# A change to a kernel

A Trainium2 kernel in raw Bass. Each change is traced through the code before it is run; then its result is given, and at the end why.

## The inputs

From the reference program:

~~~python
D_MODEL = 1024
BATCH = 1
SEQ = 512
DEPTH = 2
HGRN_HEADS = 4
HGRN_KEY = 128
HGRN_VAL = 128
HGRN_KW = HGRN_HEADS * HGRN_KEY
HGRN_VW = HGRN_HEADS * HGRN_VAL
HGRN_CHUNK = 64
POOL_WINDOWS = (2, 4, 8, 16)
POOL_GROUP = 128
POOL_WIDTH = POOL_GROUP * len(POOL_WINDOWS)
FOX_HEADS = 16
FOX_HEAD_DIM = 64
FOX_WIDTH = FOX_HEADS * FOX_HEAD_DIM
FOX_BLOCK = 128
EVEN_IN = 2 * HGRN_KW + 2 * HGRN_VW + 2 * POOL_WIDTH
EVEN_MIX = HGRN_VW + POOL_WIDTH
ODD_IN = 4 * FOX_WIDTH + FOX_HEADS
N_EVEN = (DEPTH + 1) // 2
N_ODD = DEPTH // 2
EPS = 1e-6
N_MIXERS = 3
CHUNK = 64
D_FF = 2816
LN_EPS = 1e-5
NORM_EPS = 1e-6
DN_ALPHA = (2 * DEPTH) ** 0.25
DN_BETA = (8 * DEPTH) ** -0.25
GLA_HEADS = 4
GLA_DK = D_MODEL // (2 * GLA_HEADS)
GLA_DV = D_MODEL // GLA_HEADS
GLA_KEY = GLA_HEADS * GLA_DK
GLA_VAL = GLA_HEADS * GLA_DV
GLA_RANK = 16
GLA_TAU = 16.0
GLA_SPLITS = (GLA_KEY, GLA_KEY, GLA_VAL, GLA_VAL, GLA_RANK)
RET_HEADS = 4
RET_DK = D_MODEL // RET_HEADS
ROPE_BASE = 10000.0
def setup_inputs(seed=0):
    out = dict(first_inputs(seed))
    for name, value in second_inputs(seed + 1).items():
        if name != "x":
            out[name + "_2"] = value
    return out
def setup_inputs(seed=0):
    import zlib
    import numpy as np
    out = dict(_drawn_inputs(seed))
    spreads = {}
    factors = {'hgrn_lb': 6.727,
     'hgrn_onorm_g': 6.816,
     'pool_scale': 7.462,
     'fox_qnorm_g': 8.0,
     'fox_knorm_g': 8.0,
     'gla_b_gate_2': 6.227,
     'gla_norm_g_2': 8.0,
     'ret_norm_g_2': 8.0}
    for name, (base, spread) in spreads.items():
        noise = np.random.default_rng([zlib.crc32(name.encode()), seed]).standard_normal(out[name].shape)
        drawn = base * np.exp(spread * noise) if base else spread * noise
        out[name] = __import__('jax').numpy.asarray(drawn.astype(out[name].dtype))
    for name, factor in factors.items():
        out[name] = (out[name] * factor).astype(out[name].dtype)
    return out
~~~

## The kernel

This version passes the check below. Parts that the changes do not touch are left out, as marked.

~~~python
from collections import defaultdict
from contextlib import ExitStack, contextmanager
import numpy as np
import concourse.bass as bass
from concourse import mybir
F32 = mybir.dt.float32
F32R = mybir.dt.float32r
I32 = mybir.dt.int32
ALU = mybir.AluOpType
ACT = mybir.ActivationFunctionType
AX = mybir.AxisListType.X
P = 128
T = 512
NT = T // P
D = 1024
KD = D // P
# ... lines 17 to 21 left out
DH = 64
# ... lines 23 to 26 left out
CREDIT = 512
LEVELS = (1, 2, 4, 8, 16, 32, 64)
def _columns():
    at, out = 0, {}
# ... lines 31 to 36 left out
COLS, NCOLS = _columns()
# ... lines 38 to 76 left out
    def wait(self, *tokens):
        for t in tokens:
            if isinstance(t, str):
                self.k.wait_noted(self, t)
            elif isinstance(t, (list, tuple)):
                self.wait(*t)
            elif t is not None:
                self.k.wait_token(self, t)
# ... lines 85 to 87 left out
        self.loop, self.progs, self.noted, self.found = None, [], {}, {}
# ... lines 89 to 144 left out
        per = {p.name: p.n - self.start[p.name] for p in self.k.progs}
# ... lines 146 to 153 left out
class Weights:
    def __init__(self, k, raw, hi, lo):
        self.k, self.raw, self.hi, self.lo = k, raw, hi, lo
# ... lines 157 to 171 left out
    def load(self, s, halves):
# ... lines 173 to 175 left out
        for dst, src in halves:
            sp.dma_start(dst, src).then_inc(self.loaded[s], 16)
    def convert(self, s, gate=None):
        self.n["convert"][s] += 1
        k, nc = self.k, self.k.nc
        if gate is None:
            nc.scalar.wait_ge(self.loaded[s], self.number("convert", s, k=32))
        else:
            nc.gpsimd.wait_ge(self.loaded[s], self.number("convert", s, k=32))
            po = k.prog("pool")
            po.wait("gate")
            raw = self.raw[:, s, :].rearrange("p (c n) -> p c n", n=D)
            ins = nc.gpsimd.tensor_tensor(raw, raw, gate.unsqueeze(1).broadcast_to((P, 2, D)), ALU.mult)
            ins.then_inc(po.sem, 1)
            po.n += 1
            k.prog("act").wait(Token(po, po.n, k.loop))
        k.prog("act").wait(f"used{s}")
        nc.scalar.activation(self.hi[:, s, :], self.raw[:, s, :], ACT.Copy).then_inc(self.rounded[s], 1)
        nc.vector.wait_ge(self.rounded[s], self.number("convert", s))
        nc.vector.tensor_tensor(self.lo[:, s, :], self.raw[:, s, :], self.hi[:, s, :].bitcast(F32),
                                ALU.subtract).then_inc(self.split[s], 1)
    def use(self, s):
        self.n["use"][s] += 1
        self.k.nc.tensor.wait_ge(self.split[s], self.number("use", s, plus=1))
# ... lines 200 to 204 left out
def emit(nc, ctx, k, a):
    def sb(name, shape, dt=F32, c=ctx):
        return c.enter_context(nc.sbuf_tensor(name, shape, dt))
    psum = ctx.enter_context(nc.psum_tensor("psum", [P, 8, T], F32))
    bank = [psum[:, b, :] for b in range(8)]
# ... lines 210 to 214 left out
    consts = sb("consts", [P, NCOLS])
# ... lines 216 to 220 left out
    val = sb("val", [P, 4, T])
    stat = sb("stat", [P, NT, 24])
    def const(name, lo=0, n=None):
        at, size = COLS[name]
        return consts[:, at + lo:at + lo + (size - lo if n is None else n)]
    ident, ones = const("ident"), const("ones")
    PE = Progress(k, "pe", nc.tensor, credit=CREDIT)
    SC = Progress(k, "act", nc.scalar, credit=CREDIT)
    VE = Progress(k, "dve", nc.vector, credit=CREDIT)
    PO = Progress(k, "pool", nc.gpsimd, credit=CREDIT)
    SP = Progress(k, "sp", nc.sync)
    for e in (PE, SC, VE, PO):
        e.eng.sem_inc(e.sem, CREDIT)
    W = k.weights = Weights(k, w_raw, w_hi, w_lo)
    def do(e, ins, note=None):
        ins.then_inc(e.sem, e.inc)
        e.n += e.inc
        t = Token(e, e.n, k.loop)
        if note:
            k.noted[note] = [t]
        return t
    def note(name, *tokens):
        k.noted[name] = [t for t in tokens if t is not None]
    queues = {}
    def dma(name, out, in_, eng=None):
        if name not in queues:
            queues[name] = Progress(k, "dma_" + name, eng or nc.gpsimd, inc=16)
        q = queues[name]
        return do(q, q.eng.dma_start(out, in_))
    def act(out, in_, func, *waits, **kw):
        SC.wait(*waits)
        return do(SC, nc.scalar.activation(out, in_, func, **kw))
    def tt(out, x, y, op, *waits, e=VE):
        e.wait(*waits)
        return do(e, e.eng.tensor_tensor(out, x, y, op))
    def ts(out, x, s1, s2, op0, op1, *waits, e=VE):
        e.wait(*waits)
        if s2 is None:
            return do(e, e.eng.tensor_scalar(out, x, s1, None, op0))
        return do(e, e.eng.tensor_scalar(out, x, s1, s2, op0, op1))
    def stt(out, x, s, y, op0, op1, *waits):
        VE.wait(*waits)
        return do(VE, nc.vector.scalar_tensor_tensor(out, x, s, y, op0, op1))
    def recip(out, x, *waits):
        VE.wait(*waits)
        return do(VE, nc.vector.reciprocal(out, x))
    def enter_scratch():
        for e in (SC, VE, PO):
            e.wait("scratch")
    def wait_apart(*tokens):
        VE.wait(*tokens, "spare")
        do(VE, nc.vector.memset(spare[:], 0.0), "spare")
    mult, add, sub = ALU.mult, ALU.add, ALU.subtract
# ... lines 274 to 277 left out
    def project(s, c, b, last=True):
        PE.wait(f"bank{b}", "h7")
        for kk in range(KD):
            w = slice(kk * 256 + c * P, kk * 256 + (c + 1) * P)
            ins = three(bank[b][:], w_hi[:, s, w], w_lo[:, s, w], h_hi[:, kk, :], h_lo[:, kk, :],
# ... lines 283 to 286 left out
    def project_steps(s, b0, b1):
        PE.wait(f"bank{b0}", f"bank{b1}")
        for kk in range(KD):
            PE.wait(f"h{kk}")
            for c, b in enumerate((b0, b1)):
                w = slice(kk * 256 + c * P, kk * 256 + (c + 1) * P)
                ins = three(bank[b][:], w_hi[:, s, w], w_lo[:, s, w], h_hi[:, kk, :], h_lo[:, kk, :],
# ... lines 294 to 299 left out
    def project_pair(s, b0, b1):
        for _ in project_steps(s, b0, b1):
            pass
        return k.noted["project"][0]
    def project_tokens(s, banks, c0=0, n=256, last=True):
        per = T // n
        done = []
        for t in range(NT):
            b = banks[t // per]
            if t % per == 0:
                PE.wait(f"bank{b}", "h7")
            o = bank[b][:, (t % per) * n:(t % per + 1) * n]
            for kk in range(KD):
                w = slice(kk * 256 + c0, kk * 256 + c0 + n)
                x = slice(t * P, (t + 1) * P)
                nc.tensor.matmul(o, h_hi[:, kk, x], w_hi[:, s, w], start=kk == 0, stop=False)
                nc.tensor.matmul(o, h_lo[:, kk, x], w_hi[:, s, w], start=False, stop=False)
                ins = nc.tensor.matmul(o, h_hi[:, kk, x], w_lo[:, s, w], start=False, stop=kk == KD - 1)
            if t == NT - 1 and last:
                done.append(do(PE, ins, f"used{s}"))
            elif t % per == per - 1:
                done.append(do(PE, ins))
        return done
    def split_oh(c, value, *waits, hi=oh_hi, lo=oh_lo, free="oh"):
        t1 = act(hi[:, c, :], value, ACT.Copy, free, *waits)
        t2 = tt(lo[:, c, :], value, hi[:, c, :].bitcast(F32), sub, t1)
        return t2
    def out_step(s, ready, scale=1.0, order=(0, 1), hi=oh_hi, lo=oh_lo, free="oh", then=None):
        outs = [(t, n) for t in range(NT) for n in range(2)]
        def part(j, c, first, last):
# ... lines 330 to 332 left out
            nc.tensor.matmul(bank[b][:], hi[:, c, x], w_hi[:, s, w], start=first, stop=False)
            nc.tensor.matmul(bank[b][:], lo[:, c, x], w_hi[:, s, w], start=False, stop=False)
            return nc.tensor.matmul(bank[b][:], hi[:, c, x], w_lo[:, s, w], start=False, stop=last)
        def evacuate(j, done):
# ... lines 337 to 339 left out
            e = stt(dst, bank[b][:], scale, dst, mult, add, done, "acc")
# ... lines 341 to 344 left out
        PE.wait(ready[0])
# ... lines 346 to 348 left out
        PE.wait(ready[1])
        last = None
        for j in range(8):
# ... lines 352 to 354 left out
            ins = part(j, order[1], False, True)
            if j == 7:
                done = do(PE, ins, f"used{s}")
                note(free, done)
            else:
                done = do(PE, ins)
# ... lines 361 to 368 left out
    def load_columns(s, m, cols):
        v = m.rearrange("(k p) n -> p k n", p=P)
        W.load(s, [(wview(s)[:, :, c * P:(c + 1) * P], v[:, :, bass.ds(cols[c], P)]) for c in range(2)])
    def load_wide(s, m, col):
        v = m.rearrange("(k p) n -> p k n", p=P)
        W.load(s, [(wview(s)[:, c * 4:c * 4 + 4, :], v[:, c * 4:c * 4 + 4, bass.ds(col, 256)]) for c in range(2)])
    def load_rows(s, m, rows):
        W.load(s, [(w_raw[:, s, c * D:(c + 1) * D], m[bass.ds(rows[c], P), :]) for c in range(2)])
    def sigmoid_part(tmp, x, *waits):
# ... lines 378 to 397 stand in the diff
            ("norm_g", a["norm_g"].rearrange("l (j p) -> (l j) p", p=P), 16),
            ("lb", a["hgrn_lb"].rearrange("l (j p) -> (l j) p", p=P), 12),
            ("onorm", a["hgrn_onorm_g"].rearrange("l (j p) -> (l j) p", p=P), 4),
# ... lines 401 to 420 stand in the diff
    t_vc = act(vcol[:].rearrange("p g n -> p (g n)"), bank[0][:, 0:2 * P], ACT.Copy)
    note("bank0", t_vc)
    def vc(name, j, n=1, g=0):
        return vcol[:, g, bass.ds(vec[name] + j, n)]
    lbt = sb("lbt", [P, 12])
    lb, oml = sb("lb", [P, 4]), sb("oml", [P, 4])
    x = [vcol[:, 0, vec["lb"] + 4 * r:vec["lb"] + 4 * r + 4] for r in range(3)]
    t = tt(lb[:], x[0], x[1], ALU.max, t_vc)
    t = tt(lb[:], lb[:], x[2], ALU.max, t)
    for r in range(3):
        t = tt(lbt[:, 4 * r:4 * r + 4], x[r], lb[:], sub, t)
    t = act(lbt[:], lbt[:], ACT.Exp, t)
    t = tt(lb[:], lbt[:, 0:4], lbt[:, 4:8], add, t)
    t = tt(lb[:], lb[:], lbt[:, 8:12], add, t)
    t = recip(lb[:], lb[:], t)
    t = tt(lb[:], lb[:], lbt[:, 0:4], mult, t)
    t_lb = ts(oml[:], lb[:], -1.0, 1.0, mult, add, t)
    cond = sb("cond", [P, 8])
    sg = sb("sg", [P, 8])
    t = sigmoid_part(sg[:], vc("c", 0, 8))
    t_cond = tt(cond[:], vc("c", 0, 8), sg[:], mult, t)
    mod = sb("mod", [P, 2, 24])
    first = ctx.enter_context(ExitStack())
    gate = sb("gate", [P, D], c=first)
# ... lines 445 to 464 stand in the diff
    diag4 = val[:, 3, :].rearrange("p (t n) -> p t n", n=P)
    class Boundary:
        def __init__(self, gain, shift, by_diag=False):
            self.gain, self.shift, self.by_diag = gain, shift, by_diag
            self.ready = [None] * NT
        def tile(self, t, ready):
            self.ready[t] = ready
        def features(self):
            lo4, hi4 = range(4), range(4, KD)
            order = ((0, lo4), (1, lo4), (0, hi4), (1, hi4), (2, lo4), (2, hi4), (3, lo4), (3, hi4))
            for t, chunks in order:
                PE.wait(self.ready[t])
                rhs = diag4[:, t, :] if self.by_diag else ident
                for j in chunks:
# ... lines 479 to 481 left out
                    if self.by_diag:
                        ins = nc.tensor.matmul(o, x, rhs, start=True, stop=True)
                    else:
                        ins = nc.tensor.transpose(o, x, rhs)
                done = do(PE, ins)
# ... lines 487 to 492 left out
            def parts(j):
                d = done4 if j < 4 else done
                x, v = bank[j][:], val[:, j % 4, :]
                if j % 2 == 0:
                    hi = act(h_hi[:, j, :], x, ACT.Identity, d, scale=g[:, j:j + 1], bias=b[:, j:j + 1])
                    f = act(v, x, ACT.Identity, f"val{j % 4}", scale=g[:, j:j + 1], bias=b[:, j:j + 1])
                else:
                    f = ts(v, x, g[:, j:j + 1], b[:, j:j + 1], mult, add, d, f"val{j % 4}")
                    hi = act(h_hi[:, j, :], v, ACT.Copy, f)
                note(f"bank{j}", f)
                return hi, f
            made = [parts(0)]
            for j in range(KD):
                if j + 1 < KD:
                    made.append(parts(j + 1))
                hi, f = made[j]
                t = tt(h_lo[:, j, :], val[:, j % 4, :], h_hi[:, j, :].bitcast(F32), sub, hi, f)
                note(f"val{j % 4}", t)
# ... lines 511 to 514 left out
    class Modulated(Boundary):
        def __init__(self, l):
            t = ts(col8[:, 0, :], mod[:, l, 8:16], 1.0, None, add, None, "mod", "col8")
            self.cols = tt(col8[:, 0, :], col8[:, 0, :], vc("norm_g", l * 8, 8), mult, t)
            SC.wait(self.cols)
            super().__init__(col8[:, 0, :], mod[:, l, 0:8], by_diag=True)
        def tile(self, t, ready):
            x = stat[:, t, 0:1]
            r = act(val[:, 0:2, :], acc[:, t, :].rearrange("p (a b) -> p a b", a=2), ACT.Square, ready,
# ... lines 524 to 528 left out
            self.ready[t] = ts(diag4[:, t, :], ident, x, None, mult, None, r, "transposed")
    def spread_gate(l):
        v = val[:, 0:2, :].rearrange("p a (j n) -> p (a j) n", n=P)
        t = tt(v, ident.unsqueeze(1).broadcast_to((P, KD, P)),
               mod[:, l, 16:24].unsqueeze(2).broadcast_to((P, KD, P)), mult, "mod", "val0", "val1", "val2", "val3")
        for c in range(2):
            PE.wait(t, f"bank{c}")
            tp = do(PE, nc.tensor.matmul(bank[c][:], ones, val[:, c, :], start=True, stop=True))
            note(f"val{c}", tp)
            t_g = act(gate[:, c * T:(c + 1) * T], bank[c][:], ACT.Copy, tp, "gate")
            note(f"bank{c}", t_g)
# ... lines 540 to 547 stand in the diff
            note(f"arrived{n}", dma(f"ada_first{n % RING}", first_w[:, n % RING, :].rearrange("p (k n) -> p k n", n=256),
                                    w0[:, :, n * 256:(n + 1) * 256], nc.sync))
# ... lines 550 to 566 stand in the diff
            note("mod", t)
            return t
        for e in (SC, VE, PE):
            e.wait(t_x)
        first_columns(0, 2 * NP // 3, 7)
        start = Modulated(0)
        for t in range(NT):
            start.tile(t, None)
# ... lines 575 to 582 stand in the diff
        t3 = ts(ex[:, 2, :], ex[:, 1, :], edge[:, 1:2], None, mult, None, t2)
        PE.wait(t3, f"bank{b0}", f"bank{b1}")
        for n, (b, o, j, rhs) in enumerate(((b0, 0, 0, q0[:, P:2 * P]), (b0, 1, 0, ex[:, 0, :]), (b0, 2, 0, ex[:, 2, :]),
                             (b1, 0, 1, q0[:, 2 * P:3 * P]), (b1, 1, 1, ex[:, 1, :]),
                             (b1, 2, 2, q0[:, 3 * P:4 * P]))):
            t = do(PE, nc.tensor.matmul(bank[b][:, o * P:(o + 1) * P], kend[:, j * P:(j + 1) * P],
                                        rhs, start=True, stop=True))
        note("cross", t)
        u1 = act(ST[:, P:T], bank[b0][:, 0:3 * P], ACT.Copy, t, "pv")
        u2 = act(ST[:, 640 + P:640 + 3 * P], bank[b1][:, 0:2 * P], ACT.Copy)
        u3 = act(ST[:, 1280 + P:1280 + 2 * P], bank[b1][:, 2 * P:3 * P], ACT.Copy)
# ... lines 594 to 596 left out
    def diag_scores(kk, qq, b, *waits):
        PE.wait(f"bank{b}", *waits)
        for j in range(NT):
            t = nc.tensor.matmul(bank[b][:, j * P:(j + 1) * P], kk[:, j * P:(j + 1) * P],
                                 qq[:, j * P:(j + 1) * P], start=True, stop=True)
        return do(PE, t)
    def keep_diag(ST, mask, b, t):
        diag = ST.rearrange("p (j x) -> p j x", x=640)[:, :, 0:P]
        m = mask.bitcast(I32).unsqueeze(1).broadcast_to((P, NT, P))
        wait_apart(t, "diag")
        u = do(VE, nc.vector.copy_predicated(diag, m, bank[b][:].rearrange("p (j x) -> p j x", x=P)))
# ... lines 608 to 610 left out
    def masked_diag(ST, mask, kk, qq, b, *waits):
        t = diag_scores(kk, qq, b, *waits)
        return t, keep_diag(ST, mask, b, t)
    def head_values(b, v, c, ST, *waits):
        PE.wait(f"bank{b}", *waits)
        for j in range(NT):
            ins = nc.tensor.matmul(bank[b][:, j * P:T], v[:, j, c * P:(c + 1) * P],
                                   ST[:, j * 640:j * 640 + T - j * P], start=j == 0, stop=j == NT - 1)
        return do(PE, ins)
    def tile_view(x, n=P):
        return x.rearrange("p (j n) -> p j n", n=n)
    with ExitStack() as c2:
        enter_scratch()
        s_q, s_key, s_cum = (sb(n, [P, T], c=c2) for n in ("e_q", "e_key", "e_cum"))
        s_v = sb("e_v", [P, NT, P], c=c2)
        s_ga, s_ex = val[:, 1, :], val[:, 0, 0:3 * P].rearrange("p (a n) -> p a n", n=P)
        s_u = sb("e_u", [P, 2, 16 + T], c=c2)
        s_d, s_E = sb("e_d", [P, 2, T], c=c2), sb("e_E", [P, 2, T], c=c2)
        s_qs, s_ks = sb("e_qs", [P, 2, T], c=c2), sb("e_ks", [P, 2, T], c=c2)
        s_q0, s_kend = sb("e_q0", [P, T], c=c2), sb("e_kend", [P, T], c=c2)
        s_gb = s_ks[:, 0, :]
        s_f = s_kend
# ... lines 633 to 639 stand in the diff
        t_z = do(PO, nc.gpsimd.memset(s_u[:], 0.0))
        SC.wait(t_z); VE.wait(t_z)
        def even_body(i, then=None):
            load_columns(0, even_w, (i * P, i * P + 512))
# ... lines 644 to 651 stand in the diff
            t = sigmoid_part(s_f[:], bank[1][:], tf, "cross")
            note("bank1", t)
            t = ts(s_f[:], s_f[:], oml[:, bass.ds(i, 1)], lb[:, bass.ds(i, 1)], mult, add, t)
            t_key = ts(s_key[:], s_f[:], -1.0, 1.0, mult, add, t, "e_key")
            t_q = act(s_q[:], bank[0][:], ACT.Copy, tq, "e_q")
            note("bank0", t_q)
            t = act(s_f[:], s_f[:], ACT.Ln, t_key)
            VE.wait(t)
            t_cum = do(VE, nc.vector.tensor_tensor_scan(s_cum[:], const("reset128"), s_f[:], 0.0, mult, add))
            W.convert(2)
            W.use(1)
            (tv,) = project_tokens(1, [2], 0, P, last=False)
            tga = project(1, 1, 3)
            t_v = act(s_v[:].rearrange("p t n -> p (t n)"), bank[2][:], ACT.Copy, tv, "e_v")
            note("bank2", t_v)
            W.convert(1, gate[:])
# ... lines 668 to 671 left out
            t = tt(tile_view(s_d[:, 0, :]), cum4[:, :, P - 1:P].broadcast_to((P, NT, P)), cum4, sub, "e_d0")
# ... lines 673 to 677 left out
            def level_operands(n):
                h, z = LEVELS[n], n % 2
                nb = T // (2 * h)
                q3, k3, c3, d3, E3, qs3, ks3 = (x.rearrange("p (b n) -> p b n", n=2 * h) for x in (
                    s_q[:], s_key[:], s_cum[:], s_d[:, z, :], s_E[:, z, :], s_qs[:, z, :], s_ks[:, z, :]))
                lo_, hi_ = slice(0, h), slice(h, 2 * h)
                t = tt(d3, c3, c3[:, :, h - 1:h].broadcast_to((P, nb, 2 * h)), sub, f"e_d{z}", t_cum, e=PO)
                t1 = act(E3[:, :, hi_], d3[:, :, hi_], ACT.Exp, t, f"e_E{z}")
                t2 = act(E3[:, :, lo_], d3[:, :, lo_], ACT.Exp, scale=-1.0)
                note(f"e_d{z}", t2)
                tt(qs3[:, :, hi_], q3[:, :, hi_], E3[:, :, hi_], mult, t1, t_q, f"e_qs{z}")
                t = tt(ks3[:, :, lo_], k3[:, :, lo_], E3[:, :, lo_], mult, t2)
                note(f"e_E{z}", t)
                return t
            W.use(2)
            steps = project_steps(2, 0, 1)
            ready = level_operands(0)
            td = diag_scores(s_key[:], s_q[:], 6, t_key, t_q)
            next(steps)
# ... lines 697 to 702 stand in the diff
                ready = after
                next(steps)
            u = keep_diag(ST[:], const("level", (len(LEVELS) - 1) * P, P), 6 + len(LEVELS) % 2, td)
            tu = tgb = k.noted["project"][0]
            note("e_key", td)
# ... lines 708 to 712 left out
            t = act(s_u[:, 0, 16:16 + T], bank[0][:], ACT.Copy, tu, "e_u")
            t_u = act(s_E[:, 0, :], bank[0][:], ACT.Copy, "e_E0")
            note("bank0", t_u)
            nc.scalar.preload_act_table_set("natural_log_exp_and_others")
            VE.wait(t_u)
            for n in range(4):
                sh = 2 ** n
                src, dst = s_u[:, n % 2, :], s_u[:, (n + 1) % 2, :]
                t = stt(dst[:, 16:16 + T], src[:, 16 - sh:16 - sh + T],
                        const("pool_on")[:, bass.ds(i * 4 + n, 1)], src[:, 16:16 + T], mult, add, t)
            pooled = s_u[:, 0, 16:16 + T]
            t = tt(s_u[:, 0, 16:32], s_u[:, 0, 16:32], const("pool_head")[:, bass.ds(i * 16, 16)], mult, t)
            t = stt(s_qs[:, 0, :], pooled, const("pool_w")[:, bass.ds(i, 1)], s_E[:, 0, :], mult, sub, t)
# ... lines 726 to 732 stand in the diff
            r1 = split_oh(1, s_gb, t)
            note("e_qs0", r1)
            tp = head_values(2, s_v[:], 0, ST[:], u, t_v, t_cr)
            note("pv", tp)
            note("e_v", tp)
            t = act(s_sq, bank[2][:], ACT.Square, tp, "e_qs1")
            PE.wait(t, "bank3")
            t = do(PE, nc.tensor.matmul(bank[3][:], ones, s_sq, start=True, stop=True))
            t = act(s_rs, bank[3][:], ACT.Ln, t, scale=1.0 / P, bias=eps[:, 0:1])
            note("bank3", t)
            t = act(s_rs, s_rs, ACT.Exp, t, scale=-0.5)
            t = stt(s_rs, bank[2][:], vc("onorm", i), s_rs, mult, mult, t)
            note("bank2", t)
            t = tt(s_ga, s_ga, s_rs, mult, t, t_ga)
# ... lines 747 to 753 stand in the diff
        W.convert(0)
        with k.rounds("even", NH - 1, [0, 1, 2, 1]) as i:
            even_body(i)
        even_body(NH - 1, then=lambda: Modulated(1))
# ... lines 758 to 771 stand in the diff
                        kk == 0, kk == KD - 1)
        return do(PE, ins)
    def log_sigmoid(out, tmp, xb, *waits):
        t = act(tmp, xb, ACT.Abs, *waits)
        t = act(tmp, tmp, ACT.Exp, t, scale=-1.0)
        t = act(tmp, tmp, ACT.Ln, t, bias=eps[0:tmp.shape[0], 2:3])
        return stt(out, xb, 0.0, tmp, ALU.min, sub, t)
    with ExitStack() as c2:
# ... lines 780 to 792 stand in the diff
        enter_scratch()
        gq8 = sb("o_gq8", [P, 1], c=c2)
        t_gq = ts(gq8[:], vc("qnorm", 0), DH ** -0.5, None, mult, None)
        o_qn, o_kn = sb("o_qn", [P, 2, T], c=c2), sb("o_kn", [P, 2, T], c=c2)
        o_v, o_g = sb("o_v", [P, NT, 256], c=c2), sb("o_g", [P, NT, 256], c=c2)
        o_S, o_PT = sb("o_S", [P, 3, 2, T], c=c2), sb("o_PT", [P, 2, T], c=c2)
        o_sq, o_rs = o_S[:, 0, :, :], o_PT
        o_row, o_bias = sb("o_row", [FOX_H, 2, T], c=c2), sb("o_bias", [P, 4, T], c=c2)
        o_m, o_l = sb("o_m", [P, 16], c=c2), sb("o_l", [P, 16], c=c2)
        def head_norm(dst, g, src, b, *waits):
            tb = []
            for c in range(2):
                t = act(o_sq[:, c, :], bank[src + c][:], ACT.Square, waits[c], "o_S0")
# ... lines 806 to 809 left out
            for c in range(2):
                t = act(o_rs[:, c, :], bank[b + c][:], ACT.Ln, tb[c], f"o_PT{c}", scale=1.0 / DH, bias=eps[:, 0:1])
                note(f"bank{b + c}", t)
                t = act(o_rs[:, c, :], o_rs[:, c, :], ACT.Exp, t, scale=-0.5)
                t = stt(dst[:, c, :], bank[src + c][:], g, o_rs[:, c, :], mult, mult, t, "o_qk")
                note(f"bank{src + c}", t)
                note(f"o_PT{c}", t)
            return t
        def odd_body(i, then=None):
            for s, col in ((0, 0), (1, 1024), (2, 2048), (0, 3072)):
# ... lines 820 to 825 stand in the diff
                PE.wait(t, f"bank{4 + z}")
                t = do(PE, nc.tensor.matmul(bank[4 + z][:], ones[0:FOX_H, :], o_row[:, z, :], start=True, stop=True),
# ... lines 828 to 838 stand in the diff
            tv = project_tokens(2, (6, 7))
            t_kn = head_norm(o_kn, vc("knorm", 0), 2, 4, tk, tk)
            for c in range(2):
                t_v = act(o_v[:, 2 * c:2 * c + 2, :].rearrange("p t n -> p (t n)"), bank[6 + c][:], ACT.Copy,
                          tv[c], "o_v")
                note(f"bank{6 + c}", t_v)
            W.convert(1, gate[:])
            W.use(0)
# ... lines 847 to 852 left out
            def scores(n):
# ... lines 854 to 856 left out
                for e in range(2):
                    rows = slice(e * DH, (e + 1) * DH)
# ... lines 859 to 862 left out
                y = tt(S, psum[:, b:b + 2, 0:w], o_bias[:, 2 * pair:2 * pair + 2, 0:w], add, x, f"o_S{z}", t_bias)
# ... lines 864 to 866 left out
                y = tt(d, d, const("causal_add").unsqueeze(1).broadcast_to((P, 2, P)), add, y)
                VE.wait(y)
                m = o_m[:, 2 * n:2 * n + 2]
                y = do(VE, nc.vector.tensor_reduce(m, S, AX, ALU.max))
                y = ts(m, m, -1.0, None, mult, None, y)
# ... lines 872 to 875 left out
            def values(n, e_done):
# ... lines 877 to 887 left out
                for e in range(2):
                    xs[e] = act(o_PT[:, e, 0:w], bank[e][:, 0:w], ACT.Copy, xs[e], f"o_PT{e}")
# ... lines 890 to 892 left out
                for e in range(2):
                    PE.wait(xs[e], t_v)
                    col = (t % 2) * 256 + (2 * pair + e) * DH
                    for j in range(t + 1):
                        x = nc.tensor.matmul(bank[ob][:, col:col + DH], o_PT[:, e, j * P:(j + 1) * P],
                                             o_v[:, j, (2 * pair + e) * DH:(2 * pair + e + 1) * DH],
                                             start=j == 0, stop=j == t)
                    x = do(PE, x, f"o_PT{e}")
                if pair == 1:
                    o3 = bank[ob][:, (t % 2) * 256:(t % 2) * 256 + 256].rearrange("p (h d) -> p h d", d=DH)
                    l4 = o_l[:, t * 4:t * 4 + 4]
                    r = recip(l4, l4, e_done)
                    g3 = o_g[:, t, :].rearrange("p (h d) -> p h d", d=DH)
                    q = tt(g3, g3, l4.unsqueeze(2).broadcast_to((P, 4, DH)), mult, r, t_g)
# ... lines 907 to 909 left out
            ahead, ready = [], []
            for n in range(8 + 1):
                if n < 8:
                    ahead.append(scores(n))
                if n >= 1:
                    ready.append(values(n - 1, ahead[n - 1]))
# ... lines 916 to 918 left out
            PE.wait("bank4", "bank5", ready[-1])
# ... lines 920 to 931 left out
        class Plain(Boundary):
            def rest(self):
                PO.wait("transposed")
# ... lines 935 to 942 left out
    class LayerNorm(Boundary):
        def __init__(self, l, m, final=False):
            at = (l * 3 + m) * KD
            self.final, self.out = final, []
            PO.wait("ln_vec")
            dma("ln_vec", lng[:], a["ln_g_2"][l, m].partition_broadcast(P))
            self.vec = dma("ln_vec", lnb[:], a["ln_b_2"][l, m].partition_broadcast(P))
            super().__init__(vcol[:, 1, at:at + 8], vcol[:, 1, 48 + at:56 + at])
        def begin(self):
            if not self.final:
                act(lng[:], lng[:], ACT.Copy, self.vec, scale=ALPHA)
                self.vec = act(lnb[:], lnb[:], ACT.Copy, scale=ALPHA)
            return self
        def tile(self, t, ready):
            s = stat[:, t, :]
            VE.wait(ready)
            for n in range(2):
                r = do(VE, nc.vector.bn_stats(s[:, 6 * n:6 * n + 6], acc[:, t, n * T:(n + 1) * T]))
            VE.wait(r)
            r = do(VE, nc.vector.bn_aggr(s[:, 12:14], s[:, 0:12]))
# ... lines 963 to 965 left out
            if not self.final:
                r = stt(shift, mean, -1.0, rstd, mult, mult, r)
                self.ready[t] = act(acc[:, t, :], acc[:, t, :], ACT.Identity, r, scale=rstd, bias=shift)
                return
            r = stt(acc[:, t, :], acc[:, t, :], mean, lng[:], sub, mult, r, self.vec)
            r = stt(acc[:, t, :], acc[:, t, :], rstd, lnb[:], mult, add, r)
            SP.wait(r)
            self.out.append(dma("out", a["out"].rearrange("b (t p) d -> t p (b d)", p=P)[t], acc[:, t, :], nc.sync))
        def features(self):
            if self.final:
                SP.wait(self.out[-1])
            else:
                super().features()
        def rest(self):
            for t in range(NT):
                g = tt(acc[:, t, :], acc[:, t, :], lng[:], mult, "transposed", self.vec, e=PO)
                g = tt(acc[:, t, :], acc[:, t, :], lnb[:], add, g, e=PO)
            note("acc", g)
            note("ln_vec", g)
    def ffn(l, w):
        with ExitStack() as c2:
            enter_scratch()
            f_s, f_h = sb(f"f_s{l}{w}", [P, 2, T], c=c2), sb(f"f_h{l}{w}", [P, 2, T], c=c2)
            ffn_rounds(f_s, f_h, l, w)
            note("scratch", *k.noted["h7"])
    def ffn_rounds(f_s, f_h, l, w):
        w_in, w_out = a["ffn_w_in_2"][l, w], a["ffn_w_out_2"][l, w]
        def hidden(s):
            tg = tu = project_pair(s, 2 * s, 2 * s + 1)
# ... lines 995 to 1001 left out
        def body(i, more=True, then=None):
# ... lines 1003 to 1005 left out
            W.convert(1)
            W.convert(2)
            W.use(0)
            r0 = hidden(0)
            if more:
                W.convert(0)
            W.use(1)
            r1 = hidden(1)
            W.use(2)
# ... lines 1015 to 1019 left out
        with k.rounds(f"ffn{l}{w}", n - 1, [0, 1, 2]) as i:
            body(i)
        body(n - 1, more=not final, then=then.begin())
    def gla():
        m = a["gla_w_in_2"][0]
        with ExitStack() as c2:
# ... lines 1026 to 1032 stand in the diff
            enter_scratch()
            g_wg = sb("g_wg", [16, P], c=c2)
            g_q, g_k, g_x, g_l, g_c64, g_c128 = (sb("g_" + n, [P, T], c=c2)
                                                for n in ("q", "k", "x", "l", "c64", "c128"))
            g_v, g_r = sb("g_v", [P, NT, 256], c=c2), val[:, 1:3, :]
            g_E, g_d = sb("g_E", [P, 3, T], c=c2), sb("g_d", [P, 2, T], c=c2)
            g_qd, g_kinv, g_k64, g_q0, g_kend = (sb("g_" + n, [P, T], c=c2)
                                                for n in ("qd", "kinv", "k64", "q0", "kend"))
            g_ex, g_edge = val[:, 0, 0:3 * P].rearrange("p (a n) -> p a n", n=P), sb("g_edge", [P, NT], c=c2)
# ... lines 1042 to 1048 stand in the diff
                load_wide(1, m, i * 256 + 1024)
                load_wide(2, m, i * 256 + 2048)
# ... lines 1051 to 1057 stand in the diff
                t = log_sigmoid(g_l[:], g_E[:, 0, :], g_x[:], t, "g_E")
                note("g_x", t)
# ... lines 1060 to 1068 stand in the diff
                note("bank1", t_k)
                W.convert(2)
                W.use(1)
                tv = project_tokens(1, (4, 5))
                s16 = 1.0 / 16.0
# ... lines 1074 to 1080 left out
                t = tt(tile_view(g_d[:, 0, :], 64), c8[:, :, 63:64].broadcast_to((P, 8, 64)), c8, sub, "g_sq")
                t = act(g_d[:, 0, :], g_d[:, 0, :], ACT.Exp, t, scale=s16)
                t_k64 = tt(g_k64[:], g_k[:], g_d[:, 0, :], mult, t)
                t = tt(tile_view(g_d[:, 1, :]), c4[:, :, P - 1:P].broadcast_to((P, NT, P)), c4, sub)
# ... lines 1085 to 1091 left out
                for c in range(2):
                    t_v = act(g_v[:, 2 * c:2 * c + 2, :].rearrange("p t n -> p (t n)"), bank[4 + c][:],
                              ACT.Copy, tv[c], "pv")
                    note(f"bank{4 + c}", t_v)
                W.convert(1)
                W.use(2)
                tr = project_pair(2, 2, 3)
# ... lines 1099 to 1107 left out
                PE.wait(t_v, *k.noted["bank5"], *k.noted["bank4"])
# ... lines 1109 to 1113 left out
                for c in range(2):
                    PE.wait(tsq[c])
                    ins = nc.tensor.matmul(bank[0][:], ones, g_sq[:, c, :], start=c == 0, stop=c == 1)
                t = do(PE, ins, "g_sq")
# ... lines 1118 to 1121 left out
                for c in range(2):
                    u = stt(g_sq[:, c, :], bank[6 + c][:], vc("gla_g", c), g_rs[:], mult, mult, t, "g_sq")
# ... lines 1124 to 1129 left out
                W.convert(0)
                W.use(1)
# ... lines 1132 to 1136 left out
            note("scratch", *k.noted["h7"])
    def retention():
        m = a["ret_w_in_2"][0]
        with ExitStack() as c2:
            enter_scratch()
            cos, dec = sb("r_cos", [P, T], c=c2), sb("r_dec", [P, NH, T], c=c2)
            sin, ng = val[:, 3, :], val[:, 2, :]
            dma("rope", cos[:], a["rope"][:, 0, :])
            t1 = dma("rope", sin, a["rope"][:, 1, :])
            t2 = dma("decay", dec[:], a["ret_decay"])
            t3 = dma("ret_g", ng, a["ret_norm_g_2"][0].partition_broadcast(P))
            VE.wait(t1, t2, t3)
# ... lines 1149 to 1151 left out
            ST = sb("r_ST", [P, NT, T], c=c2)
# ... lines 1153 to 1164 left out
            def body(i, then=None):
# ... lines 1166 to 1172 left out
                tq = [project_pair(0, 0, 1)]
# ... lines 1174 to 1176 left out
                tk = [project_pair(1, 2, 3)]
                t_k = rotate(kr, 2, tk)
                for half in range(2):
# ... lines 1180 to 1182 left out
                    for c in range(2):
                        b = 4 + 2 * half + c
                        t_v = act(r_v[:, 2 * c:2 * c + 2, half * 256:half * 256 + 256],
# ... lines 1186 to 1198 left out
                for j in range(NT):
                    PE.wait(f"bank{4 + j}", t_q, t_k)
                    w = T - j * P
                    for c in range(2):
                        ins = nc.tensor.matmul(bank[4 + j][:, 0:w], kr[:, c, j * P:(j + 1) * P],
# ... lines 1204 to 1209 left out
                PE.wait(t_S, t_v)
                for q in range(NT):
                    PE.wait(f"bank{q}")
                    for j in range(q + 1):
                        ins = nc.tensor.matmul(bank[q][:], ST[:, j, (q - j) * P:(q - j + 1) * P], r_v[:, j, :],
                                               start=j == 0, stop=j == q)
                    tp = do(PE, ins)
                    VE.wait(tp)
# ... lines 1218 to 1275 left out
~~~

## The check

Each version is built for the chip and then run in the instruction-level simulator with its race detector on. The run must end, and the outputs must be finite and agree with the reference within bounds. A version can fail by a data race, a semaphore race, a deadlock, NaN or inf, wrong values, a read of memory that it has not written, or a refusal by the build. The simulator fills memory that was never written with NaN and refuses most reads of bytes that still belong to an earlier tile.

## Change 1, to the kernel above

~~~diff
--- before.py
+++ after.py
@@ -378,20 +378,19 @@
         t = act(tmp, x, ACT.Exp, *waits, scale=-1.0)
         t = ts(tmp, tmp, 1.0, None, add, None, t)
         return recip(tmp, tmp, t)
-    t_consts = dma("consts", consts[:], a["consts"])
     t_x = dma("x", acc[:], a["x"].rearrange("b (t p) d -> p (b t) d", p=P))
     k.noted["acc"] = [t_x]
     vrow = val[:, 0, 0:2 * P].rearrange("p (g n) -> p g n", n=P)
-    po_t = do(PO, nc.gpsimd.memset(vrow, 0.0))
+    ve_t = do(VE, nc.vector.memset(vrow, 0.0))
     do(PO, nc.gpsimd.memset(eps[:, 0:1], EPS))
     do(PO, nc.gpsimd.memset(eps[:, 1:2], LN_EPS))
     do(PO, nc.gpsimd.memset(zero8[:], 0.0))
     do(PO, nc.gpsimd.memset(alpha[:], ALPHA))
     t_eps = do(PO, nc.gpsimd.memset(eps[:, 2:3], 1.0))
     for e in (SC, VE, PE):
-        e.wait(t_consts, t_eps)
+        e.wait(t_eps)
     vec, at = {}, 0
-    PO.wait(po_t)
+    SP.wait(ve_t)
     for name, src, n in (
             ("c", a["c"].rearrange("b (j p) -> (b j) p", p=P), 8),
             ("ada_b", a["ada_b"].rearrange("l (j p) -> (l j) p", p=P), 48),
@@ -401,20 +400,25 @@
             ("pool_scale", a["pool_scale"].rearrange("l (j p) -> (l j) p", p=P), 4),
             ("b_gate", a["gla_b_gate_2"].rearrange("l (j p) -> (l j) p", p=P), 4),
             ("gla_g", a["gla_norm_g_2"].rearrange("l (j p) -> (l j) p", p=P), 2)):
-        t_v = dma("vec", vrow[at:at + n, 0, :], src)
+        t_v = dma("vec", vrow[at:at + n, 0, :], src, nc.sync)
         vec[name] = at
         at += n
     for name, src in (("qnorm", a["fox_qnorm_g"]), ("knorm", a["fox_knorm_g"])):
         for half in range(2):
-            t_v = dma("vec", vrow[at:at + 1, 0, half * DH:(half + 1) * DH], src)
+            t_v = dma("vec", vrow[at:at + 1, 0, half * DH:(half + 1) * DH], src, nc.sync)
         vec[name] = at
         at += 1
     assert at <= P
-    t_v = dma("vec", vrow[0:48, 1, :], a["ln_g_2"].rearrange("l m (j p) -> (l m j) p", p=P))
-    t_v = dma("vec", vrow[48:96, 1, :], a["ln_b_2"].rearrange("l m (j p) -> (l m j) p", p=P))
+    t_v = dma("vec", vrow[0:48, 1, :], a["ln_g_2"].rearrange("l m (j p) -> (l m j) p", p=P), nc.sync)
+    t_v = dma("vec", vrow[48:96, 1, :], a["ln_b_2"].rearrange("l m (j p) -> (l m j) p", p=P), nc.sync)
     fb = sb("fox_b", [FOX_H, 1])
-    t_fb = dma("vec", fb[:], a["fox_b_f"].rearrange("a h -> h a"))
-    PE.wait(t_fb)
+    t_fb = dma("vec", fb[:], a["fox_b_f"].rearrange("a h -> h a"), nc.sync)
+    narrow_raw = sb("narrow_raw", [P, 2, KD, 16])
+    for n, m in enumerate((a["odd_w_in"][0][:, 4096:4112], a["gla_w_in_2"][0][:, 3072:3088])):
+        t_narrow = dma("narrow", narrow_raw[:, n, :, :], m.rearrange("(k p) n -> p k n", p=P), nc.sync)
+    t_consts = dma("consts", consts[:], a["consts"], nc.scalar)
+    for e in (SC, VE, PE):
+        e.wait(t_fb, t_consts)
     for g in range(2):
         t_tr = do(PE, nc.tensor.transpose(bank[0][:, g * P:(g + 1) * P], vrow[:, g, :], ident))
     SC.wait(t_tr)
@@ -445,20 +449,30 @@
     AR = 3
     ada_buf = ctx.enter_context(ExitStack())
     ada_loaded = [k.sem(f"s_ada_loaded{r}") for r in range(AR)]
-    def ada_group(l, i, base, b):
-        w = a["ada_w"][l].rearrange("(k p) n -> p k n", p=P)
-        PE.wait(f"bank{b}", t_cond)
+    ada_sum = val[:, 2:4, :].rearrange("p a (j n) -> p (a j) n", n=P)
+    def ada_load(i, j):
+        r = j % AR
+        SP.wait(f"ada{r}")
+        nc.sync.dma_start(ada_raw[:, r, :].rearrange("p (k n) -> p k n", n=P),
+                          a["ada_w"][1].rearrange("(k p) n -> p k n", p=P)[:, :, bass.ds(i * 768 + j * P, P)]
+                          ).then_inc(ada_loaded[r], 16)
+    def ada_piece(i, j):
+        r = j % AR
+        nc.gpsimd.wait_ge(ada_loaded[r], i * 32 + 16 * (j // AR + 1))
+        w = ada_raw[:, r, :]
+        t = tt(w.rearrange("p (k n) -> p k n", n=P), w.rearrange("p (k n) -> p k n", n=P),
+               cond[:].unsqueeze(2).broadcast_to((P, KD, P)), mult, "ada_sum", e=PO)
+        t = tt(w[:, 0:512], w[:, 0:512], w[:, 512:1024], add, t, e=PO)
+        t = tt(w[:, 0:256], w[:, 0:256], w[:, 256:512], add, t, e=PO)
+        t = tt(ada_sum[:, j, :], w[:, 0:P], w[:, P:2 * P], add, t, e=PO)
+        note(f"ada{r}", t)
+        return t
+    def ada_columns(i, b, ready):
+        PE.wait(ready, f"bank{b}")
         for j in range(6):
-            r, n = j % AR, base + j // AR + 1
-            SP.wait(f"ada{r}")
-            nc.sync.dma_start(ada_raw[:, r, :].rearrange("p (k n) -> p k n", n=P),
-                              w[:, :, bass.ds(i * 768 + j * P, P)]).then_inc(ada_loaded[r], 16)
-            nc.tensor.wait_ge(ada_loaded[r], i * 32 + 16 * n)
-            for kk in range(KD):
-                ins = nc.tensor.matmul(bank[b][:, j:j + 1], ada_raw[:, r, kk * P:(kk + 1) * P],
-                                       cond[:, kk:kk + 1], start=kk == 0, stop=kk == KD - 1)
-            t = do(PE, ins, f"ada{r}")
-        t = tt(mod[:, l, bass.ds(i * 6, 6)], bank[b][:, 0:6], vc("ada_b", l * 24 + i * 6, 6), add, t)
+            ins = nc.tensor.matmul(bank[b][:, j:j + 1], ada_sum[:, j, :], ones[:, 0:1], start=True, stop=True)
+        t = do(PE, ins, "ada_sum")
+        t = tt(mod[:, 1, bass.ds(i * 6, 6)], bank[b][:, 0:6], vc("ada_b", 24 + i * 6, 6), add, t)
         note(f"bank{b}", t)
         note("mod", t)
     even_w, odd_w = a["even_w_in"][0], a["odd_w_in"][0]
@@ -540,8 +554,8 @@
         note("gate", t_g)
     with ExitStack() as c2:
         NP = 3 * D // 256
-        RING = 6
-        first_w = sb("ada_first", [P, RING, KD * 256], c=c2)
+        RING = 5
+        first_w, first_sum = sb("ada_first", [P, RING, KD * 256], c=c2), sb("first_sum", [P, RING, 256], c=c2)
         w0 = a["ada_w"][0].rearrange("(k p) n -> p k n", p=P)
         def fetch(n):
             SP.wait(f"ada_free{n % RING}")
@@ -550,17 +564,20 @@
         for n in range(RING):
             fetch(n)
         def first_columns(n0, n1, b):
-            PE.wait(f"bank{b}", t_cond)
             for n in range(n0, n1):
-                PE.wait(f"arrived{n}")
-                for c in range(2):
-                    for kk in range(KD):
-                        ins = nc.tensor.matmul(bank[b][:, 2 * n + c:2 * n + c + 1],
-                                               first_w[:, n % RING, kk * 256 + c * P:kk * 256 + (c + 1) * P],
-                                               cond[:, kk:kk + 1], start=kk == 0, stop=kk == KD - 1)
-                t = do(PE, ins, f"ada_free{n % RING}")
+                x, w = first_sum[:, n % RING, :], first_w[:, n % RING, :]
+                VE.wait(f"arrived{n}", f"first_sum{n % RING}")
+                t = ts(x, w[:, 0:256], cond[:, 0:1], None, mult, None, t_cond)
+                for kk in range(1, KD):
+                    t = stt(x, w[:, kk * 256:(kk + 1) * 256], cond[:, kk:kk + 1], x, mult, add, t)
+                note(f"ada_free{n % RING}", t)
                 if n + RING < NP:
                     fetch(n + RING)
+                PE.wait(t, f"bank{b}")
+                for c in range(2):
+                    ins = nc.tensor.matmul(bank[b][:, 2 * n + c:2 * n + c + 1], x[:, c * P:(c + 1) * P],
+                                           ones[:, 0:1], start=True, stop=True)
+                t = do(PE, ins, f"first_sum{n % RING}")
             cols = slice(2 * n0, 2 * n1)
             t = tt(mod[:, 0, cols], bank[b][:, cols], vc("ada_b", 2 * n0, 2 * (n1 - n0)), add, t)
             note(f"bank{b}", t)
@@ -575,8 +592,9 @@
         start.features()
         first_columns(2 * NP // 3, NP, 0)
         spread_gate(0)
-    note("scratch", *k.noted["gate"])
+    note("scratch", *k.noted["h7"], *k.noted["gate"])
     ada_raw = sb("ada_raw", [P, AR, 1024], c=ada_buf)
+    PO.wait(t_cond)
     def cross_tiles(q0, kend, edge, ex, ST, vw, b0, b1, *waits):
         t1 = ts(ex[:, 0, :], q0[:, 2 * P:3 * P], edge[:, 1:2], None, mult, None, *waits)
         t2 = ts(ex[:, 1, :], q0[:, 3 * P:4 * P], edge[:, 2:3], None, mult, None)
@@ -633,7 +651,7 @@
         s_edge = sb("e_edge", [P, NT], c=c2)
         ST = sb("e_ST", [P, NT * 640], c=c2)
         s_sq, s_rs = s_qs[:, 1, :], s_ks[:, 1, :]
-        s_pw = sb("e_pw", [P, P], c=c2)
+        s_pw = val[:, 0, 3 * P:T]
         do(PO, nc.gpsimd.memset(ST[:], 0.0))
         do(PO, nc.gpsimd.memset(s_qs[:], 0.0))
         do(PO, nc.gpsimd.memset(s_ks[:], 0.0))
@@ -644,8 +662,12 @@
             load_columns(1, even_w, (i * P + 1024, i * P + 1536))
             load_columns(2, even_w, (i * P + 2048, i * P + 2560))
             PO.wait("e_pw")
-            t_pw = dma("pool_w", s_pw[:], a["pool_w"][0][bass.ds(i, 1)].rearrange("g c d -> (g c) d"))
+            t_pw = dma("pool_w", s_pw, a["pool_w"][0][bass.ds(i, 1)].rearrange("g c d -> (g c) d"))
             load_rows(1, a["even_w_out"][0], (i * P, i * P + 512))
+            for j in range(6):
+                ada_load(i, j)
+            ada_piece(i, 0)
+            ada_piece(i, 1)
             W.convert(1)
             W.use(0)
             tq = tf = project_pair(0, 0, 1)
@@ -697,6 +719,8 @@
             for n in range(len(LEVELS)):
                 z = n % 2
                 after = level_operands(n + 1) if n + 1 < len(LEVELS) else None
+                if n in (1, 3, 4, 5):
+                    t_ada = ada_piece(i, {1: 2, 3: 3, 4: 4, 5: 5}[n])
                 u = keep_diag(ST[:], ident if n == 0 else const("level", (n - 1) * P, P), 6 + z, td)
                 td = diag_scores(s_ks[:, z, :], s_qs[:, z, :], 7 - z, ready)
                 note(f"e_qs{z}", td)
@@ -726,7 +750,7 @@
             note("e_E0", t)
             note("e_u", t)
             PE.wait(t, "bank0", t_pw, t_pw)
-            t = do(PE, nc.tensor.matmul(bank[0][:], s_pw[:], s_qs[:, 0, :], start=True, stop=True))
+            t = do(PE, nc.tensor.matmul(bank[0][:], s_pw, s_qs[:, 0, :], start=True, stop=True))
             note("e_pw", t)
             t = stt(s_gb, bank[0][:], vc("pool_scale", i), s_gb, mult, mult, t, t_gb)
             note("bank0", t)
@@ -747,7 +771,7 @@
             note("e_qs1", t)
             r0 = split_oh(0, s_ga, t)
             note("e_ga", r0)
-            ada_group(1, i, 0, 7)
+            ada_columns(i, 7, t_ada)
             W.convert(0)
             W.use(1)
             out_step(1, (r1, r0), order=(1, 0), then=then and then())
@@ -758,14 +782,12 @@
         spread_gate(1)
     note("scratch", *k.noted["h7"], *k.noted["gate"])
     ada_buf.close()
-    def narrow(m, col, b, ctx2, name):
-        raw = sb(name + "_raw", [P, KD, 16], c=ctx2)
+    def narrow(n, b, ctx2, name):
         hi, lo = sb(name + "_hi", [P, KD, P], F32R, ctx2), sb(name + "_lo", [P, KD, P], F32R, ctx2)
-        t0 = dma(name, raw[:], m.rearrange("(k p) n -> p k n", p=P)[:, :, col:col + 16])
-        t1 = do(PO, nc.gpsimd.memset(hi[:].bitcast(F32), 0.0))
-        t2 = do(PO, nc.gpsimd.memset(lo[:].bitcast(F32), 0.0))
-        t3 = act(hi[:, :, 0:16], raw[:], ACT.Copy, t0, t2)
-        t4 = tt(lo[:, :, 0:16], raw[:], hi[:, :, 0:16].bitcast(F32), sub, t3)
+        t1 = do(VE, nc.vector.memset(hi[:].bitcast(F32), 0.0))
+        do(VE, nc.vector.memset(lo[:].bitcast(F32), 0.0))
+        t3 = act(hi[:, :, 0:16], narrow_raw[:, n, :, :], ACT.Copy, t_narrow, t1)
+        t4 = tt(lo[:, :, 0:16], narrow_raw[:, n, :, :], hi[:, :, 0:16].bitcast(F32), sub, t3)
         PE.wait(t4, "h7", f"bank{b}")
         for kk in range(KD):
             ins = three(bank[b][:], hi[:, kk, :], lo[:, kk, :], h_hi[:, kk, :], h_lo[:, kk, :],
@@ -780,13 +802,13 @@
         enter_scratch()
         cum = sb("o_cum", [FOX_H, T], c=c2)
         with ExitStack() as c3:
-            t = narrow(odd_w, 4096, 0, c3, "fl")
+            t = narrow(0, 0, c3, "fl")
             xb, tmp, lf = (sb(n, [FOX_H, T], c=c3) for n in ("fl_x", "fl_t", "fl_l"))
             t = act(xb[:], bank[0][0:FOX_H, :], ACT.Identity, t, bias=fb[:, 0:1])
             note("bank0", t)
             t = log_sigmoid(lf[:], tmp[:], xb[:], t)
-            PO.wait(t)
-            t1 = do(PO, nc.gpsimd.memset(tmp[:], 1.0))
+            VE.wait(t)
+            t1 = do(VE, nc.vector.memset(tmp[:], 1.0))
             VE.wait(t1, t)
             t_cum = do(VE, nc.vector.tensor_tensor_scan(cum[:], tmp[:], lf[:], 0.0, mult, add))
             note("scratch", t_cum)
@@ -820,6 +842,11 @@
                 load_wide(s, odd_w, i * 256 + col)
             load_rows(1, a["odd_w_out"][0], (i * 256, i * 256 + P))
             W.convert(1)
+            W.use(0)
+            tq = project_pair(0, 0, 1)
+            W.convert(2)
+            W.use(1)
+            tk = project_pair(1, 2, 3)
             for hh in range(4):
                 z = hh % 2
                 t = ts(o_row[:, z, :], cum[:], ident[0:FOX_H, bass.ds(i * 4 + hh, 1)], -1.0, mult, mult, f"o_row{z}")
@@ -828,11 +855,6 @@
                        f"o_row{z}")
                 t_bias = act(o_bias[:, hh, :], bank[4 + z][:], ACT.Copy, t, "o_bias")
                 note(f"bank{4 + z}", t_bias)
-            W.use(0)
-            tq = project_pair(0, 0, 1)
-            W.convert(2)
-            W.use(1)
-            tk = project_pair(1, 2, 3)
             t_qn = head_norm(o_qn, gq8[:, 0:1], 0, 4, tq, tq)
             W.convert(0)
             W.use(2)
@@ -1026,7 +1048,7 @@
             enter_scratch()
             low = sb("g_low", [16, T], c=c2)
             with ExitStack() as c3:
-                t = narrow(m, 3072, 0, c3, "gl")
+                t = narrow(1, 0, c3, "gl")
                 t_low = act(low[:], bank[0][0:16, :], ACT.Copy, t)
                 note("bank0", t_low)
                 note("scratch", t_low)
@@ -1042,7 +1064,7 @@
             ST = sb("g_ST", [P, NT * 640], c=c2)
             g_sq, g_rs = g_d, g_x
             t_z = do(PO, nc.gpsimd.memset(ST[:], 0.0))
-            SC.wait(t_z); VE.wait(t_z); PE.wait(t_low)
+            SC.wait(t_z); VE.wait(t_z)
             nc.scalar.preload_act_table_set("natural_log_exp_and_others")
             def body(i, then=None):
                 load_columns(0, m, (i * P, i * P + 512))
@@ -1051,7 +1073,10 @@
                 load_rows(1, a["gla_w_out_2"][0], (i * 256, i * 256 + P))
                 PO.wait("g_wg")
                 t_wg = dma("w_gate", g_wg[:], a["gla_w_gate_2"][0][:, bass.ds(i * P, P)])
-                PE.wait(t_wg, "bank2")
+                W.convert(1)
+                W.use(0)
+                tq = tk = project_pair(0, 0, 1)
+                PE.wait(t_low, t_wg, "bank2")
                 t = do(PE, nc.tensor.matmul(bank[2][:], g_wg[:], low[:], start=True, stop=True), "g_wg")
                 t = act(g_x[:], bank[2][:], ACT.Identity, t, "g_x", bias=vc("b_gate", i))
                 note("bank2", t)
@@ -1060,9 +1085,6 @@
                 VE.wait(t, "g_c")
                 do(VE, nc.vector.tensor_tensor_scan(g_c64[:], const("reset64"), g_l[:], 0.0, mult, add))
                 t_c = do(VE, nc.vector.tensor_tensor_scan(g_c128[:], const("reset128"), g_l[:], 0.0, mult, add))
-                W.convert(1)
-                W.use(0)
-                tq = tk = project_pair(0, 0, 1)
                 t_q = act(g_q[:], bank[0][:], ACT.Copy, tq, "g_q", scale=P ** -0.5)
                 note("bank0", t_q)
                 t_k = act(g_k[:], bank[1][:], ACT.Copy, tk, "g_k")
~~~

### Trace

1. Hunks in order.
- Setup: the `vrow` memset moves to VectorE. The "vec" DMAs move to `nc.sync`, and `consts` moves to the scalar queue and is waited for later. `narrow_raw` is added (2*8*16*4 = 1024 B per partition).
- `ada_group` splits into `ada_load` (SP, `ada_raw` slot `j % AR`, semaphore `ada_loaded[r]`), `ada_piece` (Pool, into `ada_sum` = `val[:, 2:4, :]`) and `ada_columns` (PE, bank 7).
- First stage: `RING` 6 to 5, `first_sum` added, products on VectorE. "scratch" gains "h7", and Pool waits for `t_cond`.
- Even: `s_pw` becomes `val[:, 0, 384:512]`. Six `ada_load` calls open the body, pieces 0 and 1 follow, pieces 2 to 5 sit in the level loop, and `ada_columns` replaces `ada_group`.
- `narrow` reads `narrow_raw`, with its memsets on VectorE; so is the `tmp` memset.
- Odd: the projections move before the bias loop. GLA: the projection moves before the gate matmul, and the `t_low` wait moves into the body.

2. Setup: do the "vec" DMAs write before the memset lands? `SP.wait(ve_t)` precedes the loop and all of them issue from SP, so no. Are the rows complete when PE transposes? All use one semaphore, and `t_fb` carries its cumulative total. Only when every DMA has posted its 16 is that total reached. `e.wait(t_fb, t_consts)` stands before the transposes that read `vrow` and `ident`. Printed uses of `consts` come after that line. The memset and `eps` writes need none.

3. First stage, n = 0: VectorE waits for `arrived0` and `first_sum0`, writes `x` = `first_sum[:, 0, :]`, then seven `stt` steps update it in place. Each passes the previous `t`, so read-after-write on the engine has its semaphore. `note(ada_free0, t)` names the last read of `first_w` slot 0, and `fetch(5)` waits for it. n = 5 reuses slot 0 after `first_sum0`, noted by PE once both matmuls are issued. n = 11 fetches nothing, since 16 < 12 is false. The column matmuls each have `start=True, stop=True` into a distinct column. `start` clears bits and not data, so earlier columns keep their values. Space here falls: 48 KiB becomes 40 + 5 KiB.

4. Is `val[:, 2:4, :]` free during the even rounds? `s_ga` is `val[:, 1]`, `s_ex` is `val[:, 0, 0:384]` and `s_pw` is `val[:, 0, 384:512]`, so nothing overlaps. The earlier users are the features and `spread_gate(0)`, and "scratch" now holds "h7" and "gate", on which Pool waits through `enter_scratch`. The line that notes "h7" is left out. Later, `Modulated(1).tile` writes `diag4` = `val[:, 3]`. It depends on `out_step` matmuls that PE runs after `ada_columns`, and matmuls complete in order.

5. Now `ada_raw`, with `AR = 3` unchanged. The body emits:
`for j in range(6): ada_load(i, j)` and only then `ada_piece(i, 0)`.
Each load does `r = j % AR`, `SP.wait(f"ada{r}")`, then `dma_start(ada_raw[:, r, :] ...).then_inc(ada_loaded[r], 16)`.
By hand for round 0:
- j = 0 goes to slot 0, j = 1 to slot 1, j = 2 to slot 2.
- j = 3 goes to slot 0 again, 4 to slot 1, 5 to slot 2.
What does "ada0" name when j = 3 is emitted? The only printed writer of the name is `note(f"ada{r}", t)` in `ada_piece`, and `ada_piece(i, 0)` has not been emitted for this round. At best the name holds the previous round's piece 3, the very token j = 0 waited for. In round 0 there is no piece at all yet.

6. Could some other wait hold load 3 back? SP carries six consecutive waits and starts, and nothing printed between them waits for `ada_loaded[0]` or for a piece of this round. So load 3 is issued straight after load 2, while load 0 may still be in flight. Both write all 1024 floats of `ada_raw[:, 0, :]`. The Trainium skill's page "DMA: Bandwidth & Descriptors" says two DMAs through one engine or queue are not ordered on completion; only the full semaphore orders them. The two writes are therefore unordered.

7. The reader side, round 0: piece 0 waits for `ada_loaded[0] >= 0*32 + 16*1 = 16`, and then Pool multiplies slot 0 in place. Load 3 writes the same bytes with no order against it. If load 3 lands first, piece 0 consumes columns of j = 3. If it lands after, it overwrites the products between the Pool steps. Piece 3 waits for 32, which is met, but its slot may already have been scaled and folded by piece 0. A middle trip, i = 1: the waits are 48 and 64, and load 0 waits for round 0's piece 3, so crossing rounds is sound; inside the round the same collision repeats. i = 3 is the same. The same DMA page also warns that two DMAs in flight on one semaphore can let the lower threshold pass early, so the wait at 16 can be met by a mix of the two. That is a semaphore fault on top of the overlap.

8. Can this be a deadlock instead? SP waits only for tokens already signalled, Pool waits for loads that will finish, and PE waits for `t_ada`, so there is no cycle.

9. Remaining Pool and PE work. `cond` is ordered by `PO.wait(t_cond)`. Each fold passes `t`, and the operands are SBUF. `t_ada` ends as piece 5, set at n = 5, since n runs 0 to 6. `ada_columns` waits for it and for "bank7", and the next round's piece 0 waits for "ada_sum".

10. `narrow`: `t3` waits for `t_narrow` and the `hi` memset. The `lo` memset is followed by a VectorE write of `lo[:, :, 0:16]` with no wait naming it, though `t4` waits for SC in between. Both are writes on one strict-FIFO engine; the Trainium skill does not say that write-after-write needs a semaphore there. This stays a minor doubt, and it comes later in the program.

11. Odd and GLA: the moved projections write banks 0 to 3 and the bias loop writes banks 4 and 5, each behind its bank wait. In GLA `low` is guarded by `PE.wait(t_low, t_wg, "bank2")`. The handling of an outer token inside a round is in left-out lines.

12. Weighing: the certain fault is that loads 3 to 5 reuse slots 0 to 2 with no wait for this round's pieces. It is met in the first even round, when the second write of slot 0 overlaps the first write or Pool's access. The semaphore ambiguity comes from the same lines and shows at Pool's later wait. Wrong values would follow only if the detector were silent. The forecast is a data race on `ada_raw`.

Verdict before the run: it fails with a data race (chance of passing: 4 in 100).

### Result

The version failed with a data race.

~~~text
RaceCondition: Single-core race (core 0)
WRITE(ada_raw) without proper synchronization with prior op WRITE(ada_raw) that updates s_ada_loaded0 to 16, but this WRITE only waited on s_ada_loaded0 >= 0. Both are SDMA packets (numbered per (queue, engine) ring, over the whole run, in the order their producers registered them): prior is packets on HWDGE queue of SP (qSPDynamicHW) engines 0,1,2,3,4,5,6,7,8,9,10,11,12,13,14,15 (#37 on engine 0); current is packets on HWDGE queue of SP (qSPDynamicHW) engines 0,1,2,3,4,5,6,7,8,9,10,11,12,13,14,15 (#40 on engine 0): same ring (engine 0), but no packet from #37 up to (not including) #40 carries [cut]
Prior Instruction I-616 :  SP DMACopy out=[dt.float32@ada_raw_set:[[3072, 128], [128, 8], [1, 128]], R64[SP_bcreg0_lo:SP_bcreg0_hi]] in=[dt.float32@in_ada_w_set:R[SP_tmp_614][[3072, 128], [393216, 8], [1, 128]], R64[SP_bcreg0_lo:SP_bcreg0_hi]] queue=qSPDynamicHW mode=Copy oob_is_err=True cce_op=AluOpType.bypass single_packet=False ant_dge_precooked=True  update:S[s_ada_loaded0]+=16
Current Instruction I-637 :  SP DMACopy out=[dt.float32@ada_raw_set:[[3072, 128], [128, 8], [1, 128]], R64[SP_bcreg0_lo:SP_bcreg0_hi]] in=[dt.float32@in_ada_w_set:R[SP_tmp_635][[3072, 128], [393216, 8], [1, 128]], R64[SP_bcreg0_lo:SP_bcreg0_hi]] queue=qSPDynamicHW mode=Copy oob_is_err=True cce_op=AluOpType.bypass single_packet=False ant_dge_precooked=True  update:S[s_ada_loaded0]+=16
~~~

## Trying a fix

Steps 5 and 6 found it: I-616 is load 0, I-637 is load 3, both writing slot 0 of `ada_raw`, the latter behind only `s_ada_loaded0 >= 0`. The message is cut after "carries". A repair must emit loads 3 to 5 after pieces 0 to 2.

~~~diff
--- before.py
+++ after.py
@@ -665,8 +665,9 @@
             t_pw = dma("pool_w", s_pw, a["pool_w"][0][bass.ds(i, 1)].rearrange("g c d -> (g c) d"))
             load_rows(1, a["even_w_out"][0], (i * P, i * P + 512))
-            for j in range(6):
+            for j in range(AR):
                 ada_load(i, j)
-            ada_piece(i, 0)
-            ada_piece(i, 1)
+            for j in range(2):
+                ada_piece(i, j)
+                ada_load(i, j + AR)
             W.convert(1)
             W.use(0)
@@ -722,4 +723,6 @@
                 if n in (1, 3, 4, 5):
                     t_ada = ada_piece(i, {1: 2, 3: 3, 4: 4, 5: 5}[n])
+                if n == 1:
+                    ada_load(i, 2 + AR)
                 u = keep_diag(ST[:], ident if n == 0 else const("level", (n - 1) * P, P), 6 + z, td)
                 td = diag_scores(s_ks[:, z, :], s_qs[:, z, :], 7 - z, ready)
~~~

Each reload now waits for the last Pool step of the piece that used its slot, so both the data and the increment to 32 follow the wait at 16. The counts stay at two loads per slot and round. SP waits for pieces 0 to 2, whose loads precede those waits, so no cycle appears. No space is added. The main remaining risk is a fault hidden later, such as the unwaited `lo` memset in `narrow`. Chance of passing: 77 in 100.

The patched version failed with a data race.

~~~text
RaceCondition: Single-core race (core 0)
WRITE(fl_lo) without proper synchronization with prior op WRITE(fl_lo) which is DVE instruction #413, but this WRITE is only synchronized with DVE instructions through #412.
Prior Instruction I-2455 : DVE Memset out=[dt.float32@fl_lo_set:[[1024, 128], [1, 1024]]] mode=Const constant=0  update:S[s_dve]++1
Current Instruction I-2460 : DVE TensorTensor wait:S[s_act]>=700 out=[dt.float32r@fl_lo_set:[[1024, 128], [128, 8], [1, 16]]] in=[dt.float32@narrow_raw_set:[[256, 128], [1, 128]], dt.float32@fl_hi_set:[[1024, 128], [128, 8], [1, 16]]] op=AluOpType.subtract  update:S[s_dve]++1
~~~

### A second try, on top of the first

The `ada_raw` race is gone, so the first cause was right; the run now reaches the fault that it hid, the doubt of step 10. In `narrow`, called as "fl", prior DVE instruction #413 is I-2455, the memset of all 1024 floats of `fl_lo`. Current I-2460, `t4`, writes 16 of every 128 columns there, but waits only for `s_act` at 700, from `t3`. `t3` waited for `t1`, the `hi` memset that stands just before, so the order reaches #412 and stops one short. The line `do(VE, nc.vector.memset(lo[:].bitcast(F32), 0.0))` dropped the token `t2` that the old Pool pair passed on. A repair must keep `t2` and hand it to `t4`, the only writer after that memset. Both calls, "fl" and "gl", share these lines.

~~~diff
--- before.py
+++ after.py
@@ -789,7 +789,7 @@
         hi, lo = sb(name + "_hi", [P, KD, P], F32R, ctx2), sb(name + "_lo", [P, KD, P], F32R, ctx2)
         t1 = do(VE, nc.vector.memset(hi[:].bitcast(F32), 0.0))
-        do(VE, nc.vector.memset(lo[:].bitcast(F32), 0.0))
+        t2 = do(VE, nc.vector.memset(lo[:].bitcast(F32), 0.0))
         t3 = act(hi[:, :, 0:16], narrow_raw[:, n, :, :], ACT.Copy, t_narrow, t1)
-        t4 = tt(lo[:, :, 0:16], narrow_raw[:, n, :, :], hi[:, :, 0:16].bitcast(F32), sub, t3)
+        t4 = tt(lo[:, :, 0:16], narrow_raw[:, n, :, :], hi[:, :, 0:16].bitcast(F32), sub, t2, t3)
         PE.wait(t4, "h7", f"bank{b}")
         for kk in range(KD):
~~~

VectorE now waits for its own count through #413 before it writes the 16 columns, and that memset stands earlier in its queue, so the wait cannot block. No instruction that counts and no bytes are added. The GLA call gains the same order. What remains open is the moved projections and `t_low`, an outer token now waited for inside the GLA rounds, whose handling lies in left-out lines; the odd and GLA stages have not yet run in this version. Chance of passing: 82 in 100.

The patched version passed the check.

The pass confirms both patches together, including the "gl" call, which no run tested alone. The reload order and the `t2` wait cure the faults; given up is issuing loads 3 to 5 ahead of every piece: loads 3 and 4 now wait for pieces 0 and 1, and load 5 moves into the level loop behind piece 2. In the last forecast, "the odd and GLA stages have not yet run" is false of odd: `narrow(0, 0, c3, "fl")` belongs to it and had begun. The word "must" in both tries is too strong: six slots, with the counts adjusted and the 12 KiB a partition freed that three more slots need, would also have kept the loads of a round apart, and `t2` handed to `t3`, as before the change, would also have reached `t4`. That the first try adds no cycle rests partly on left-out lines, the waits in `W.load` and the handling of a round's end; the pass shows that no deadlock arose in the run. The patched version was not run on a chip.

## Why change 1 failed

The deciding rule for the loads is in the Trainium skill's page "DMA: Bandwidth & Descriptors": the same engine or queue does not order two DMAs; the full completion semaphore does. The old `ada_group` was protected because each trip loaded, made PE wait for the load, and noted `ada{r}` before the slot came round again.

The second fault has its own rule. In this check, queue order on VectorE does not order two writes of the same bytes: the later write needs a wait for a count that covers the earlier one, or an explicit drain between the two. Of VectorE's earlier work, a wait on ScalarE covers only what ScalarE itself had waited for, directly or through another engine, and `t3` had waited for `t1`, not for the `lo` memset. Before the change the second Pool memset's count, `t2`, reached VectorE through `t3`.

The first fault could do harm on a chip too: the writes are unordered, and load 3 can replace slot 0 while Pool still needs it. No run shows the values that would result, nor what the second fault would do there.

The trace in hindsight. The forecast of a data race on `ada_raw` was right. Steps 5 and 6 decided it, by finding that load 3 is emitted before any piece of its round has noted `ada0`. The result confirms the write-write pair. It does not report step 7's further consequences, Pool reading a slot being overwritten and a count of 16 made of mixed increments; both follow from the code and the DMA page, and the order in the patched version excludes both. Step 10 named the right line but weighed it too lightly: its "minor doubt" about the `lo` memset was a second data race, which the first one hid, and the strict FIFO that it leaned on did not satisfy the check. Steps 4 and 11 left points to unprinted lines, the note of "h7" and the handling of an outer token inside a round; the patched version passed with both as they stand. Step 4 also counted `spread_gate(0)` among the earlier users of `val[:, 2:4, :]`, though it writes only `val[:, 0:2, :]`. Step 8 was too strong in saying that SP waits only for tokens already signalled: in round 1 load 0 waits for round 0's piece 3, and no printed line shows that piece finished when SP gets there.

To carry over. When loads into a ring of slots are hoisted ahead of their consumers, check at each load that reuses a slot whether the release name it waits for has already been noted by the consumer of that slot's previous load. A wait on an older token orders the load only after that older use, an absent token orders nothing, and one DMA queue does not order the two writes. When a memset moves to the engine that later writes the same bytes, give the later write a wait that reaches the memset, by its own token or through another engine's: queue order alone does not pass the check.
